# Finer probability signalling in attention, and a reordered attention and convolution tail on PE and DVE

A Trainium2 kernel in raw Bass, reviewed for correctness before it was run.

## The reference

~~~python
import jax, jax.numpy as jnp
from jax import lax
import numpy as np
import math
D_MODEL = 1024
BATCH = 1
SEQ = 256
DEPTH = 2
ATTN_HEADS = 8
ATTN_HEAD_DIM = 64
ATTN_WIDTH = ATTN_HEADS * ATTN_HEAD_DIM
IDX_HEADS = 4
IDX_HEAD_DIM = 64
MAX_TOPK = 256
Q_BLOCK = 128
HGRN_HEADS = 4
HGRN_KEY_DIM = 128
HGRN_VAL_DIM = 128
HGRN_F_WIDTH = HGRN_HEADS * HGRN_KEY_DIM
HGRN_WIDTH = HGRN_HEADS * HGRN_VAL_DIM
HGRN_CHUNK = 64
D_FF = -(-8 * D_MODEL // (3 * 256)) * 256
ROPE_THETA = 10000.0
EPS = 1e-6
IN_WIDTHS = (ATTN_WIDTH, ATTN_WIDTH, ATTN_WIDTH,
             IDX_HEADS * IDX_HEAD_DIM, IDX_HEAD_DIM, IDX_HEADS,
             HGRN_F_WIDTH, HGRN_F_WIDTH, HGRN_WIDTH, HGRN_WIDTH,
             D_MODEL, D_MODEL)
D_IN = sum(IN_WIDTHS)
def rmsnorm(x, g):
    xf = x.astype(jnp.float32)
    xf = xf * lax.rsqrt(jnp.mean(xf * xf, axis=-1, keepdims=True) + EPS)
    return xf.astype(x.dtype) * g
def rope_tables(positions, dim):
    inv = ROPE_THETA ** (-jnp.arange(0, dim, 2, dtype=jnp.float32) / dim)
    ang = positions.astype(jnp.float32)[..., None] * inv
    return jnp.cos(ang)[:, :, None, :], jnp.sin(ang)[:, :, None, :]
def apply_rope(x, cos, sin):
    half = x.shape[-1] // 2
    x1 = x[..., :half].astype(jnp.float32)
    x2 = x[..., half:].astype(jnp.float32)
    return jnp.concatenate([x1 * cos - x2 * sin, x2 * cos + x1 * sin], axis=-1).astype(x.dtype)
def dsa_attention(q, k, v, qi, ki, wi):
    B, T, H, Dh = q.shape
    topk = min(MAX_TOPK, T // 4)
    nb = T // Q_BLOCK
    scale = Dh ** -0.5
    key_pos = jnp.arange(T)
    ki32 = ki.astype(jnp.float32)
    gather = jax.vmap(lambda a, i: a[i])
    def to_blocks(a):
        return a.reshape((B, nb, Q_BLOCK) + a.shape[2:]).swapaxes(0, 1)
    def block_fn(args):
        qb, qib, wib, start = args
        qpos = start + jnp.arange(Q_BLOCK)
        visible = key_pos[None, :] <= qpos[:, None]
        rel = jax.nn.relu(jnp.einsum('bqhd,bsd->bqhs', qib.astype(jnp.float32), ki32))
        score = jnp.einsum('bqh,bqhs->bqs', wib.astype(jnp.float32), rel)
        score = jnp.where(visible[None], score, -jnp.inf)
        _, idx = lax.top_k(score, topk)
        k_sel = gather(k, idx).astype(jnp.float32)
        v_sel = gather(v, idx).astype(jnp.float32)
        logits = jnp.einsum('bqhd,bqkhd->bhqk', qb.astype(jnp.float32), k_sel) * scale
        valid = idx <= qpos[None, :, None]
        logits = jnp.where(valid[:, None], logits, -jnp.inf)
        p = jax.nn.softmax(logits, axis=-1)
        return jnp.einsum('bhqk,bqkhd->bqhd', p, v_sel).astype(q.dtype)
    starts = jnp.arange(nb) * Q_BLOCK
    out = lax.map(block_fn, (to_blocks(q), to_blocks(qi), to_blocks(wi), starts))
    return out.swapaxes(0, 1).reshape(B, T, H * Dh)
def hgrn2_chunked(q, k, v, log_f):
    B, T, H, dk = q.shape
    dv = v.shape[-1]
    C = HGRN_CHUNK
    nc = T // C
    def chunks(a):
        return a.reshape(B, nc, C, H, a.shape[-1]).transpose(1, 0, 3, 2, 4)
    b = jnp.cumsum(chunks(log_f), axis=3)
    causal = jnp.tril(jnp.ones((C, C), dtype=bool))
    def step(S, xs):
        qc, kc, vc, bc = xs
        inter = jnp.einsum('bhtd,bhde->bhte', qc * jnp.exp(bc), S)
        diff = bc[:, :, :, None, :] - bc[:, :, None, :, :]
        decay = jnp.exp(jnp.where(causal[:, :, None], diff, -jnp.inf))
        A = jnp.einsum('bhtd,bhsd,bhtsd->bhts', qc, kc, decay)
        intra = jnp.einsum('bhts,bhse->bhte', A, vc)
        b_last = bc[:, :, -1:, :]
        S = jnp.exp(b_last[:, :, 0, :])[..., None] * S + jnp.einsum(
            'bhsd,bhse->bhde', kc * jnp.exp(b_last - bc), vc)
        return S, inter + intra
    S0 = jnp.zeros((B, H, dk, dv), jnp.float32)
    _, o = lax.scan(step, S0, (chunks(q), chunks(k), chunks(v), b))
    return o.transpose(1, 0, 3, 2, 4).reshape(B, T, H, dv)
def first_inputs(seed: int = 0) -> dict:
    key = jax.random.key(seed)
    ks = jax.random.split(key, 16)
    f32 = jnp.float32
    x = jax.random.normal(ks[0], (BATCH, SEQ, D_MODEL), f32)
    offset = jax.random.randint(ks[1], (BATCH, 1), 0, 4096, dtype=jnp.int32)
    positions = offset + jnp.arange(SEQ, dtype=jnp.int32)[None, :]
    res_scale = (2 * DEPTH) ** -0.5
    w_in = jax.random.normal(ks[2], (DEPTH, D_MODEL, D_IN), f32) * D_MODEL ** -0.5
    w_proj_attn = jax.random.normal(ks[3], (DEPTH, ATTN_WIDTH, D_MODEL), f32) * ATTN_WIDTH ** -0.5
    w_proj_hgrn = jax.random.normal(ks[4], (DEPTH, HGRN_WIDTH, D_MODEL), f32) * HGRN_WIDTH ** -0.5
    w_out = jax.random.normal(ks[5], (DEPTH, D_MODEL, D_MODEL), f32) * D_MODEL ** -0.5 * res_scale
    norm_mix = 1.0 + 0.02 * jax.random.normal(ks[6], (DEPTH, D_MODEL), f32)
    norm_ffn = 1.0 + 0.02 * jax.random.normal(ks[7], (DEPTH, D_MODEL), f32)
    q_norm = 1.0 + 0.02 * jax.random.normal(ks[8], (DEPTH, ATTN_HEAD_DIM), f32)
    k_norm = 1.0 + 0.02 * jax.random.normal(ks[9], (DEPTH, ATTN_HEAD_DIM), f32)
    hgrn_norm = 1.0 + 0.02 * jax.random.normal(ks[10], (DEPTH, HGRN_VAL_DIM), f32)
    hgrn_lower_bound = 0.5 * jax.random.normal(ks[11], (DEPTH, HGRN_F_WIDTH), f32)
    w_ffn_in = jax.random.normal(ks[12], (DEPTH, D_MODEL, 2 * D_FF), f32) * D_MODEL ** -0.5
    w_ffn_out = jax.random.normal(ks[13], (DEPTH, D_FF, D_MODEL), f32) * D_FF ** -0.5 * res_scale
    return {"x": x, "positions": positions, "w_in": w_in, "w_proj_attn": w_proj_attn,
            "w_proj_hgrn": w_proj_hgrn, "w_out": w_out, "norm_mix": norm_mix, "norm_ffn": norm_ffn,
            "q_norm": q_norm, "k_norm": k_norm, "hgrn_norm": hgrn_norm,
            "hgrn_lower_bound": hgrn_lower_bound, "w_ffn_in": w_ffn_in, "w_ffn_out": w_ffn_out}
def first_block(x, positions, w_in, w_proj_attn, w_proj_hgrn, w_out, norm_mix, norm_ffn,
              q_norm, k_norm, hgrn_norm, hgrn_lower_bound, w_ffn_in, w_ffn_out):
    B, T, _ = x.shape
    cos, sin = rope_tables(positions, ATTN_HEAD_DIM)
    split_points = list(np.cumsum(IN_WIDTHS)[:-1])
    lb_all = jnp.cumsum(jax.nn.softmax(hgrn_lower_bound.astype(jnp.float32), axis=0), axis=0)
    lb_all = lb_all - lb_all[:1]
    for l in range(DEPTH):
        h = rmsnorm(x, norm_mix[l])
        proj = h @ w_in[l]
        aq, ak, av, iq, ik, iw, hq, hf, hi, hg, ga, gb = jnp.split(proj, split_points, axis=-1)
        aq = apply_rope(rmsnorm(aq.reshape(B, T, ATTN_HEADS, ATTN_HEAD_DIM), q_norm[l]), cos, sin)
        ak = apply_rope(rmsnorm(ak.reshape(B, T, ATTN_HEADS, ATTN_HEAD_DIM), k_norm[l]), cos, sin)
        av = av.reshape(B, T, ATTN_HEADS, ATTN_HEAD_DIM)
        iq = apply_rope(iq.reshape(B, T, IDX_HEADS, IDX_HEAD_DIM), cos, sin) * (IDX_HEAD_DIM ** -0.5)
        ik = apply_rope(ik[:, :, None, :], cos, sin)[:, :, 0, :]
        iw = iw * (IDX_HEADS ** -0.5)
        y_attn = dsa_attention(aq, ak, av, iq, ik, iw)
        lb = lb_all[l].reshape(HGRN_HEADS, HGRN_KEY_DIM)
        hf32 = hf.astype(jnp.float32).reshape(B, T, HGRN_HEADS, HGRN_KEY_DIM)
        log_f = jnp.logaddexp(jnp.log(lb), jnp.log1p(-lb) + jax.nn.log_sigmoid(hf32))
        k_in = -jnp.expm1(log_f)
        q_h = jax.nn.silu(hq.astype(jnp.float32)).reshape(B, T, HGRN_HEADS, HGRN_KEY_DIM)
        v_h = hi.astype(jnp.float32).reshape(B, T, HGRN_HEADS, HGRN_VAL_DIM)
        o = hgrn2_chunked(q_h, k_in, v_h, log_f).astype(x.dtype)
        o = rmsnorm(o, hgrn_norm[l]) * jax.nn.silu(hg.reshape(B, T, HGRN_HEADS, HGRN_VAL_DIM))
        y_hgrn = o.reshape(B, T, HGRN_WIDTH)
        merged = jax.nn.sigmoid(ga) * (y_attn @ w_proj_attn[l]) + jax.nn.sigmoid(gb) * (y_hgrn @ w_proj_hgrn[l])
        x = x + merged @ w_out[l]
        h = rmsnorm(x, norm_ffn[l])
        g, u = jnp.split(h @ w_ffn_in[l], 2, axis=-1)
        x = x + (jax.nn.silu(g) * u) @ w_ffn_out[l]
    return x
DEPTH_2 = 1
D_MIX = D_MODEL
ATTN_WIDTH_2 = D_MIX // 2
HEAD_DIM = 64
N_HEADS = ATTN_WIDTH_2 // HEAD_DIM
CONV_WIDTH = D_MIX - ATTN_WIDTH_2
CONV_GROUPS = CONV_WIDTH // HEAD_DIM
CONV_K = 31
D_IN_2 = 3 * ATTN_WIDTH_2 + N_HEADS + 2 * CONV_WIDTH
D_FF_2 = int(math.ceil((8 * D_MODEL / 3) / 256) * 256)
N_MOD = 6
def rms_norm(x, g):
    xf = x.astype(jnp.float32)
    y = xf * lax.rsqrt(jnp.mean(xf * xf, axis=-1, keepdims=True) + EPS)
    return (y * g.astype(jnp.float32)).astype(x.dtype)
def layer_norm(x, g, b):
    xf = x.astype(jnp.float32)
    mu = jnp.mean(xf, axis=-1, keepdims=True)
    var = jnp.mean(jnp.square(xf - mu), axis=-1, keepdims=True)
    y = (xf - mu) * lax.rsqrt(var + EPS)
    return (y * g.astype(jnp.float32) + b.astype(jnp.float32)).astype(x.dtype)
def fox_attention(q, k, v, log_f):
    B, S, H, Dh = q.shape
    nb = S // Q_BLOCK
    scale = Dh ** -0.5
    cum = jnp.cumsum(log_f, axis=1)
    cum_k = jnp.transpose(cum, (0, 2, 1))[:, :, None, :]
    q_blocks = jnp.transpose(q.reshape(B, nb, Q_BLOCK, H, Dh), (1, 0, 2, 3, 4))
    c_blocks = jnp.transpose(cum.reshape(B, nb, Q_BLOCK, H), (1, 0, 3, 2))
    k_pos = jnp.arange(S, dtype=jnp.int32)
    def one_block(args):
        i, q_blk, c_blk = args
        s = jnp.einsum('bqhd,bkhd->bhqk', q_blk, k).astype(jnp.float32) * scale
        s = s + c_blk[..., None] - cum_k
        q_pos = i * Q_BLOCK + jnp.arange(Q_BLOCK, dtype=jnp.int32)
        mask = k_pos[None, :] <= q_pos[:, None]
        s = jnp.where(mask[None, None], s, -jnp.inf)
        p = jax.nn.softmax(s, axis=-1)
        return jnp.einsum('bhqk,bkhd->bqhd', p.astype(v.dtype), v)
    outs = lax.map(one_block, (jnp.arange(nb, dtype=jnp.int32), q_blocks, c_blocks))
    return jnp.transpose(outs, (1, 0, 2, 3, 4)).reshape(B, S, H * Dh)
def causal_depthwise_conv(u, w, b):
    C = u.shape[-1]
    out = lax.conv_general_dilated(
        u, w[:, None, :].astype(u.dtype), window_strides=(1,), padding=((CONV_K - 1, 0),),
        dimension_numbers=('NWC', 'WIO', 'NWC'), feature_group_count=C)
    return out + b.astype(u.dtype)
def hybrid_mixer(h, w_in, b_f, conv_w, conv_b, conv_ln_g, conv_ln_b, w_o):
    B, S, _ = h.shape
    proj = h @ w_in
    splits = [ATTN_WIDTH_2, 2 * ATTN_WIDTH_2, 3 * ATTN_WIDTH_2, 3 * ATTN_WIDTH_2 + N_HEADS,
              3 * ATTN_WIDTH_2 + N_HEADS + CONV_WIDTH]
    q, k, v, f_logit, conv_val, conv_gate = jnp.split(proj, splits, axis=-1)
    q = q.reshape(B, S, N_HEADS, HEAD_DIM)
    k = k.reshape(B, S, N_HEADS, HEAD_DIM)
    v = v.reshape(B, S, N_HEADS, HEAD_DIM)
    log_f = jax.nn.log_sigmoid((f_logit + b_f).astype(jnp.float32))
    attn = fox_attention(q, k, v, log_f)
    u = conv_val * jax.nn.sigmoid(conv_gate)
    u = causal_depthwise_conv(u, conv_w, conv_b)
    u = jax.nn.silu(layer_norm(u, conv_ln_g, conv_ln_b))
    return jnp.concatenate([attn, u], axis=-1) @ w_o
def swiglu_ffn(h, w_ffn_in, w_ffn_out):
    g, u = jnp.split(h @ w_ffn_in, 2, axis=-1)
    return (jax.nn.silu(g) * u) @ w_ffn_out
def second_inputs(seed: int = 0) -> dict:
    key = jax.random.key(seed)
    ks = jax.random.split(key, 24)
    f32 = jnp.float32
    L, D = DEPTH_2, D_MODEL
    def nrm(k, shape, s):
        return jax.random.normal(k, shape, f32) * s
    x = jax.random.normal(ks[0], (BATCH, SEQ, D), f32)
    c = jax.random.normal(ks[1], (BATCH, D), f32)
    w_in = jnp.concatenate([
        nrm(ks[2], (L, D, 3 * ATTN_WIDTH_2), D ** -0.5),
        nrm(ks[3], (L, D, N_HEADS), 0.5 * D ** -0.5),
        nrm(ks[4], (L, D, 2 * CONV_WIDTH), D ** -0.5),
    ], axis=-1)
    b_f = 2.5 + 0.5 * jax.random.normal(ks[5], (L, N_HEADS), f32)
    conv_w = nrm(ks[6], (L, CONV_K, CONV_WIDTH), CONV_K ** -0.5)
    conv_b = nrm(ks[7], (L, CONV_WIDTH), 0.01)
    conv_ln_g = 1.0 + nrm(ks[8], (L, CONV_WIDTH), 0.05)
    conv_ln_b = nrm(ks[9], (L, CONV_WIDTH), 0.01)
    w_o = nrm(ks[10], (L, D_MIX, D), D_MIX ** -0.5)
    w_ffn_in = nrm(ks[11], (L, D, 2 * D_FF_2), D ** -0.5)
    w_ffn_out = nrm(ks[12], (L, D_FF_2, D), D_FF_2 ** -0.5)
    mix_pre_g = 1.0 + nrm(ks[13], (L, D), 0.05)
    mix_post_g = 1.0 + nrm(ks[14], (L, D), 0.05)
    ffn_pre_g = 1.0 + nrm(ks[15], (L, D), 0.05)
    ffn_post_g = 1.0 + nrm(ks[16], (L, D), 0.05)
    ada_w = nrm(ks[17], (L, D, N_MOD * D), 0.5 * D ** -0.5)
    ada_b = nrm(ks[18], (L, N_MOD * D), 0.01)
    return {"x": x, "c": c, "w_in": w_in, "b_f": b_f, "conv_w": conv_w, "conv_b": conv_b,
            "conv_ln_g": conv_ln_g, "conv_ln_b": conv_ln_b, "w_o": w_o,
            "w_ffn_in": w_ffn_in, "w_ffn_out": w_ffn_out,
            "mix_pre_g": mix_pre_g, "mix_post_g": mix_post_g,
            "ffn_pre_g": ffn_pre_g, "ffn_post_g": ffn_post_g,
            "ada_w": ada_w, "ada_b": ada_b}
def second_block(x, c, w_in, b_f, conv_w, conv_b, conv_ln_g, conv_ln_b, w_o,
              w_ffn_in, w_ffn_out, mix_pre_g, mix_post_g, ffn_pre_g, ffn_post_g,
              ada_w, ada_b):
    c_act = jax.nn.silu(c)
    for i in range(DEPTH_2):
        mod = c_act @ ada_w[i] + ada_b[i]
        sh1, sc1, g1, sh2, sc2, g2 = [m[:, None, :] for m in jnp.split(mod, N_MOD, axis=-1)]
        h = rms_norm(x, mix_pre_g[i]) * (1.0 + sc1) + sh1
        y = hybrid_mixer(h, w_in[i], b_f[i], conv_w[i], conv_b[i], conv_ln_g[i], conv_ln_b[i], w_o[i])
        x = x + g1 * rms_norm(y, mix_post_g[i])
        h = rms_norm(x, ffn_pre_g[i]) * (1.0 + sc2) + sh2
        y = swiglu_ffn(h, w_ffn_in[i], w_ffn_out[i])
        x = x + g2 * rms_norm(y, ffn_post_g[i])
    return x
def setup_inputs(seed=0):
    out = dict(first_inputs(seed))
    for name, value in second_inputs(seed + 1).items():
        if name != "x":
            out[name + "_2"] = value
    return out
def reference(
    x, positions, w_in, w_proj_attn, w_proj_hgrn, w_out, norm_mix, norm_ffn, q_norm, k_norm,
    hgrn_norm, hgrn_lower_bound, w_ffn_in, w_ffn_out, c_2, w_in_2, b_f_2, conv_w_2, conv_b_2,
    conv_ln_g_2, conv_ln_b_2, w_o_2, w_ffn_in_2, w_ffn_out_2, mix_pre_g_2, mix_post_g_2,
    ffn_pre_g_2, ffn_post_g_2, ada_w_2, ada_b_2,
):
    x = first_block(
        x, positions, w_in, w_proj_attn, w_proj_hgrn, w_out, norm_mix, norm_ffn, q_norm, k_norm,
        hgrn_norm, hgrn_lower_bound, w_ffn_in, w_ffn_out,
    )
    return second_block(
        x, c_2, w_in_2, b_f_2, conv_w_2, conv_b_2, conv_ln_g_2, conv_ln_b_2, w_o_2, w_ffn_in_2,
        w_ffn_out_2, mix_pre_g_2, mix_post_g_2, ffn_pre_g_2, ffn_post_g_2, ada_w_2, ada_b_2,
    )
_drawn_inputs = setup_inputs
def setup_inputs(seed=0):
    import zlib
    import numpy as np
    out = dict(_drawn_inputs(seed))
    spreads = {}
    factors = {'norm_mix': 4.07,
     'norm_ffn': 4.4,
     'q_norm': 8.0,
     'k_norm': 8.0,
     'hgrn_norm': 8.0,
     'hgrn_lower_bound': 6.234,
     'conv_b_2': 64.0,
     'conv_ln_g_2': 37.312,
     'conv_ln_b_2': 200.0,
     'mix_pre_g_2': 13.019,
     'mix_post_g_2': 34.224,
     'ffn_pre_g_2': 27.312,
     'ffn_post_g_2': 36.6,
     'ada_b_2': 4.0}
    for name, (base, spread) in spreads.items():
        noise = np.random.default_rng([zlib.crc32(name.encode()), seed]).standard_normal(out[name].shape)
        drawn = base * np.exp(spread * noise) if base else spread * noise
        out[name] = __import__('jax').numpy.asarray(drawn.astype(out[name].dtype))
    for name, factor in factors.items():
        out[name] = (out[name] * factor).astype(out[name].dtype)
    return out
~~~

## The kernel before

This version passed the check below.

Parts that the change does not touch are left out, as marked.

~~~python
import math
from contextlib import ExitStack
import numpy as np
import concourse.bass as bass
from concourse import mybir
F32 = mybir.dt.float32
F32R = mybir.dt.float32r
I32 = mybir.dt.int32
U8 = mybir.dt.uint8
ALU = mybir.AluOpType
ACT = mybir.ActivationFunctionType
AX = mybir.AxisListType.X
P = 128
D = 1024
T = 256
NT = T // P
KC = D // P
DH = 64
H = 8
IH = 4
TOPK = 64
RH = 4
CH = 64
FF = 2816
FS = FF // 256
CONV_K = 31
CONV_PE = 23
SCALE = DH ** -0.5
EPS = 1e-6
NEG = -1e30
TAKEN = -3e38
LEVELS = (1, 2, 4, 8, 16, 32, 64)
LEVEL_BANK = (2, 3, 1, 2, 3, 0, 1, 2)
RAW = 6
SPL = 3
UC = 256
COLS = {}
# ... lines 38 to 41 left out
NPAR = sum(n for _, n in COLS.values())
CCOLS = {"ident": (0, 128), "vis": (128, 256), "inv": (384, 32), "eps": (416, 1)}
NCON = 417
W_AQ, W_AK, W_AV, W_IQ, W_IK, W_HQ, W_HF, W_HI, W_HG, W_GA, W_GB = (
    0, 512, 1024, 1536, 1792, 1860, 2372, 2884, 3396, 3908, 4932)
IKW = DH + IH
V_Q, V_K, V_V, V_F, V_VAL, V_GATE = 0, 512, 1024, 1536, 1544, 2056
PADW = T + CONV_K - 1
# ... lines 50 to 78 left out
UNITS = plan_units()
U0 = {b: min(n for n, u in enumerate(UNITS) if u[1] == b) for b in range(3)}
UOUT = {b: min(n for n, u in enumerate(UNITS) if u[0] in ("out", "tout") and u[1] == b) for b in range(3)}
UFF = {b: min(n for n, u in enumerate(UNITS) if u[:2] == ("gate", b)) for b in range(3)}
ADA_LAYER = 12
ADA_STEP = (1, 2, 3, 3, 4, 5, 5, 6, 6, 7, 8, 8)
ADA_STEPS = sorted(set(ADA_STEP))
ADA_GROUPS = [[j for j in range(ADA_LAYER) if ADA_STEP[j] == i] for i in ADA_STEPS]
ADA_AFTER = {UFF[b] + n: ADA_LAYER * b + j for b in range(2)
# ... lines 88 to 90 left out
LANDED = []
# ... lines 92 to 97 left out
NTH_NORM = {1: 0, 3: 1, 4: 2, 5: 3}
# ... lines 99 to 135 left out
BANKS, MOD_FREE = plan_banks()
def build(nc, a, out):
# ... lines 138 to 185 left out
    AT = at("AT", [P, RH, 3, P], F32, 167)
# ... lines 187 to 261 left out
    S = [nc.alloc_psum_tensor(f"stream{i}", [P, 512], F32)[:] for i in range(4)]
    A = [nc.alloc_psum_tensor(f"steps{i}", [P, 512], F32)[:] for i in range(4)]
# ... lines 264 to 276 left out
            self.last = (self.sem, self.count)
            return self.sem, 1
        def mark(self, event):
            event.seen += 1
            self.last = (event.sem, event.seen)
            return event.sem, 1
    landed = [sem(f"raw_landed{i}") for i in range(RAW)]
    ada_landed = [sem(f"ada_landed{i}") for i in range(2)]
    split_hi, split_lo, unit_done = sem("split_hi"), sem("split_lo"), sem("unit_done")
    def lo_at(m):
        return split_lo, m + 1
    ada_summed, ada_done = sem("ada_summed"), sem("ada_done")
    evac = {"act": sem("evac_by_act"), "dve": sem("evac_by_dve")}
    x_in = [sem(f"x_in{j}") for j in range(4)]
    gains_in, par_in, masks_in, out_done = sem("gains_in"), sem("params_in"), sem("masks_in"), sem("out_done")
    ones_set, cact_set = Event("ones_set"), Event("cact_set")
    rope_arg, rope_trig, lb_exp, lb_set, lb_max = (Event(n) for n in ("rope_arg", "rope_trig", "lb_exp", "lb_set", "lb_max"))
    n_sq, n_ms, n_rs, n_hn, n_hi, n_lo = (Event(n, k) for n, k in (
        ("norm_squares", 4), ("norm_sum", 1), ("norm_rstd", 1), ("norm_out", 4), ("norm_hi", 4), ("norm_lo", 4)))
    n_fold, p_fold = Event("norm_squares_folded", 4), Event("post_squares_folded", 4)
    p_sq, p_ms, p_rs = Event("post_squares", 4), Event("post_sum"), Event("post_rstd")
    x_hi, x_lo, n_rt, rt_set = Event("x_gained_hi", 4), Event("x_gained_lo", 4), Event("rstd_turned"), Event("rstd_of_token_set")
    sg_silu, d_part = Event("gate_silu_set", 2), Event("down_part", 3)
    x_new = Event("x_updated", 4)
    y_copied = Event("y2_copied", 4)
    x2_new = Event("x2_updated", 4)
    g_diag, g_row, g_set = Event("gain_diagonals_set"), Event("gain_rows", 2), Event("gain_rows_set", 2)
    x_turned, x_set, o_sq2, o_rs2 = Event("x_turned", 4), Event("x_tm_set", 4), Event("out_squares", 4), Event("out_rstd", 2)
    x_scaled, x_sq2, x_ms2 = Event("x_tm_scaled_by_act", 2), Event("x_tm_squares"), Event("x_tm_mean_squares")
    p_part, x_rs, x_norm, h_turned = Event("out_part", 3), Event("x_tm_rstd"), Event("x_tm_normed_set", 2), Event("h_turned", 4)
    ada_hi, ada_lo = sem("ada_hi"), sem("ada_lo")
    ada_read = Event("modulation_read", len(ADA_GROUPS))
    evac["mod"] = ada_read.sem
    gains_set, ones_rounded = Event("gains_set"), Event("ones_rounded")
    sh_hi, sh_lo, v_sig, g_silu = (Event(n) for n in ("shift_hi", "shift_lo", "value_gate_set", "shifted_silu_set"))
    i_rot, i_t, iT_set = Event("index_rotated", 2), Event("index_transposed", 2), Event("index_T_set", 2)
    s_mm, s_relu, s_used, s_sel = (Event(n, k) for n, k in (
        ("score_products", 2), ("score_relu", 2), ("relu_used", 2), ("selected", 2)))
    qk_sq, qk_ss, qk_rs, qk_rot, qk_t, qkT_set = (Event(n, k) for n, k in (
        ("qk_squares", 2), ("qk_sums", 2), ("qk_rstd", 2), ("qk_rotated", 2), ("qk_transposed", 4), ("qkT_set", 4)))
    a_lg, a_mx, a_ex, a_pt, a_pte, a_pv, a_y, a_yt, a_hi, a_lo = (Event(n, k) for n, k in (
        ("logits", 8), ("row_max_set", 2), ("probs_set", 2), ("probs_transposed", 6), ("probsT_set", 6),
        ("attended", 2), ("y_scaled", 2), ("y_transposed", 2), ("ya_hi_set", 2), ("ya_lo_set", 2)))
    r_k, r_m, r_lv, r_o, r_sq, r_var, r_rs, r_y, r_hi, r_lo, r_free, r_copy = (
        Event(n, k) for n, k in (
            ("keys_set", 1), ("decayed", 8),
            ("pair_products", 10), ("recurrence_out", 2), ("o_squares", 2), ("o_sum", 2), ("o_rstd", 2),
            ("yh_set", 1), ("yh_hi_set", 1), ("yh_lo_set", 1), ("pairs_taken", 5), ("blocks_copied", 3)))
    k_long, k_pack = Event("keys_decayed", 6), Event("keys_packed", 7)
    flip_set = Event("reversed_ident_set")
    r_back, r_back_set = Event("values_turned_back"), Event("values_reversed")
    r_diag, m_half = Event("diagonals_taken", 2), Event("merge_half", 2)
    g_sig, g_scaled = Event("gates_set", 2), Event("gates_scaled", 3)
    f_act, q_act, hg_act = Event("forget_set", 2), Event("hgrn_q_set", 2), Event("hgrn_gate_set", 2)
    g_mix, g_hi, g_lo = Event("mixed", 4), Event("mixed_hi", 4), Event("mixed_lo", 4)
    y_pv, y_y, y_yt, y_hi, y_lo = (Event("second_" + n, 2) for n in ("attended", "y_scaled", "y_transposed", "ya_hi_set", "ya_lo_set"))
    f_gu, f_hi, f_lo = Event("gu_set", FS), Event("gu_hi_set", FS), Event("gu_lo_set", FS)
    evac["gu"] = f_gu.sem
    c_diag, c_tap = Event("diagonals_set", 3), Event("last_chunk_summed")
    h_first, h_first_hi = Event("third_first_normed"), Event("third_first_hi")
    c_fold2 = Event("conv_squares_folded")
    c_rows, v_set = Event("cum_rows_set"), Event("values_set")
    c_f, c_cum, c_fold, c_ms, c_mu, c_cen, c_sq, c_var, c_rs, c_aff, c_act, c_hi, c_lo = (
        Event(n, k) for n, k in (
            ("f_parts", 1), ("cum_set", 1), ("conv_folded", 1), ("conv_sum", 1), ("conv_mean", 1),
            ("conv_centred", 1), ("conv_squares", 1), ("conv_var", 1), ("conv_rstd", 1), ("conv_affine", 4),
            ("conv_silu", 4), ("conv_hi_set", 4), ("conv_lo_set", 4)))
    def name_of(m):
        return UNITS[m][2]
    def unit(b, name):
        return next(m for m, u in enumerate(UNITS) if u[1] == b and u[2] == name and u[0] in ("tm", "tw", "fm"))
    def ncols(m):
        return {"down": UC, "merge": UC, "tout": UC}.get(UNITS[m][0], UNITS[m][4])
    def held(m):
        return 2048 if UNITS[m][0] in ("down", "merge", "tout") else (4 if UNITS[m][0] == "tw" else KC) * ncols(m)
    def bank(m, i=0):
        return S[BANKS[m][0][i]]
    def evacuated(m):
        return evac[evac_engine(UNITS[m])], BANKS[m][2]
    HEAD_ORDER = (0, 2, 1, 3, 4, 6, 5, 7)
    conv_bank = bank(UOUT[2] + 3)
    turn_bank = [bank(UOUT[2] + j) for j in range(3)]
    y_bank = [A[1], turn_bank[0]]
# ... lines 360 to 425 left out
    def _(pe):
# ... lines 427 to 564 left out
        def norm_sum(ni):
            for j in range(4):
                pe.wait_ge(*n_fold.at(ni, j))
                mm = pe.matmul(A[0][:, 0:T], ones, hn[:, 2 * j, :], start=j == 0, stop=j == 3)
            mm.then_inc(n_ms.sem, 1)
        def square_sum(ni, j):
            pe.wait_ge(*n_sq.at(ni, j))
            for k in (2 * j, 2 * j + 1):
                mm = pe.matmul(A[0][:, 0:T], ones, hn[:, k, :], start=k == 0, stop=k == KC - 1)
            if j == 3:
                mm.then_inc(n_ms.sem, 1)
        def normed(ni, pairs=range(4)):
            return {2 * j: [n_lo.at(NTH_NORM[ni], j)] for j in pairs}
        def gained(ni, pairs=range(4)):
            return {2 * j: [x_lo.at(ni, j)] for j in pairs}
        def transposes(dst_banks, src, ev, chunks):
            for c in range(chunks):
                for t in range(NT):
                    mm = pe.transpose(dst_banks[c // 2][:, T * (c % 2) + P * t:T * (c % 2) + P * t + P],
                                      src[:, t, P * c:P * c + P], ident)
                if c % 2 == 1 or chunks == 1:
                    mm.then_inc(ev.sem, 1)
        def attend(b, qt, free):
            n_s = P * (qt + 1)
            qs = slice(P * qt, P * qt + P)
            B = A
            for x in free:
                pe.wait_ge(*x)
            for n, h in enumerate(HEAD_ORDER):
                if (b, qt, n) == (2, 1, 4):
                    yield
                    pe.wait_ge(*a_lo.at(2, 0))
                o = DH * (h % 2)
                dst = logit_bank(B, h)[:, 0:n_s]
                if b == 2:
                    mm = pe.matmul(dst, qa[0:DH + H, h, qs], ka[0:DH + H, h, 0:n_s], start=True, stop=True)
                else:
                    mm = pe.matmul(dst, qT[o:o + DH, h // 2, qs], kT[o:o + DH, h // 2, 0:n_s], start=True, stop=True)
                if n % 2:
                    mm.then_inc(a_lg.sem, 1)
            yield
            pe.wait_ge(*a_ex.at(b, qt))
            n_t = 0
            for h in range(H):
                for s in range(qt + 1):
                    mm = pe.transpose(B[n_t // 4][:, P * (n_t % 4):P * (n_t % 4) + P], pr[:, h, P * s:P * s + P], ident)
                    n_t += 1
                    if n_t % 4 == 0:
                        mm.then_inc(a_pt.sem, 1)
            yield
            if (b, qt) == (2, 1):
                for half in range(2):
                    for h in range(4 * half, 4 * half + 4):
                        if h % 2 == 0:
                            pe.wait_ge(*a_pte.at(b, 2 + h // 2))
                        for s in range(2):
                            mm = pe.matmul(B[2 * half][:, DH * (h - 4 * half):DH * (h - 4 * half) + DH], prT[:, h, s, :],
                                           v[:, s, DH * h:DH * h + DH], start=s == 0, stop=s == 1)
                    mm.then_inc(y_pv.sem, 1)
                for half in range(2):
                    yield
                    if half:
                        for e, n in BANKS[UOUT[2]][1]:
                            pe.wait_ge(evac[e], n)
                    pe.wait_ge(*y_y.at(0, half))
                    for c in range(2):
                        mm = pe.transpose(y_bank[half][:, P * c:P * c + P],
                                          ytm[:, 1, 256 * half + P * c:256 * half + P * c + P], ident)
                    mm.then_inc(y_yt.sem, 1)
                yield
                return
            pv = B[2] if qt == 0 else B[0]
            for h in range(H):
                if h % (4 // (qt + 1)) == 0:
                    pe.wait_ge(*a_pte.at(b, (0, 2)[qt] + h // (4 // (qt + 1))))
                for s in range(qt + 1):
                    mm = pe.matmul(pv[:, DH * h:DH * h + DH], prT[:, h, s, :], v[:, s, DH * h:DH * h + DH],
                                   start=s == 0, stop=s == qt)
            mm.then_inc(a_pv.sem, 1)
            yield
            pe.wait_ge(*a_y.at(b, qt))
            dst = B[3] if qt == 0 else B[1]
            for c in range(4):
                mm = pe.transpose(dst[:, P * c:P * c + P], ytm[:, qt, P * c:P * c + P], ident)
            mm.then_inc(a_yt.sem, 1)
            yield
# ... lines 651 to 851 left out
            stream(2)
            stream(1, {2 * j: [g_lo.at(b, j)] for j in range(4)})
            stream(3)
            feed_forward(b)
        pe.wait_ge(*ones_set.at(0))
        mixer(0)
        mixer(1)
        pe.wait_ge(*sh_lo.at(0))
        stream(1, gained(4))
        norm_sum(4)
        stream(1)
        pe.wait_ge(*n_rs.at(4))
        turn_x(0)
        turn_x(1)
        stream(1, normed(4))
        turn_x(2)
        turn_x(3)
        stream(6)
        pe.wait_ge(*c_rows.at(0))
        pe.wait_ge(*x_set.upto(0))
        first = attend(2, 0, [evacuated(unit(2, "k1"))])
        second = attend(2, 1, [a_pte.at(2, 1)])
        taps = last_chunk()
        next(first)
        stream(1)
        next(first)
        stream(1)
        next(second)
        pe.wait_ge(*evacuated(unit(2, "v1")))
        next(first)
        next(taps)
        next(first)
        next(taps)
        next(second)
        next(taps)
        next(second)
        next(second)
        pe.wait_ge(*c_fold.at(0))
        mm = pe.matmul(conv_bank[:, T:2 * T], ones, hn2[:, 0, :], start=True, stop=True)
        mm.then_inc(c_ms.sem, 1)
        next(second)
        pe.wait_ge(*c_fold2.at(0))
        mm = pe.matmul(conv_bank[:, 0:T], ones, scr[:, 0, :], start=True, stop=True)
        mm.then_inc(c_var.sem, 1)
        next(second)
        stream(2)
        gain_rows(0)
        stream(2)
        gain_rows(1)
        feed_forward(2)
    @block.scalar
    def _(act):
        lane = Lane("act_lane")
        cur = [0]
        act.dma_start(par, a["params"]).then_inc(gains_in, 16)
        load_x(act, 0)
        load_x(act, 2)
        act.preload_act_table_set("natural_log_exp_and_others")
        def f(out_, in_, func, **kw):
            return act.activation(out_, in_, func, **kw)
        def split(m):
            if m >= len(UNITS):
                return
            act.wait_ge(landed[m % RAW], LANDED[m])
            if m >= SPL:
                act.wait_ge(unit_done, m - SPL + 1)
            n = held(m)
            f(wh[m % SPL][:, 0:n], raw[m % RAW][:, 0:n], ACT.Copy).then_inc(split_hi, 1)
        def step():
            cur[0] += 1
        def split_ahead():
            split(cur[0] - 1 + SPL)
        def tick(n=1):
            for _ in range(n):
                step()
                split_ahead()
        def here():
            return cur[0] - 1
        def emptied():
            lane.last = (evac["act"], BANKS[here()][2])
            return evac["act"], 1
        def unit_in(m=None):
            act.wait_ge(unit_done, (here() if m is None else m) + 1)
        def b2(m):
            return bank(m).rearrange("p (c t) -> p c t", c=2)
        def rstd(dst, src, n, ev_in, ev_out, load=True):
            if load:
# ... lines 939 to 1000 left out
            out_factor(1)
            for j in range(4):
                x_squares(j)
            act.wait_ge(*x_ms2.at(0))
            f(rs_x, rest_x, ACT.Ln, scale=1.0 / D, bias=eps).then_inc(*lane.step())
            act.wait_ge(*lane.last)
            f(rs_x, rs_x, ACT.Exp, scale=-0.5).then_inc(*lane.mark(x_rs))
            act.wait_ge(*lane.last)
            for j in (2, 3):
                f(xn[:, j, :], x_tm[:, j, :], ACT.Copy, scale=rs_x[:, 1:2]).then_inc(*lane.mark(x_scaled))
            for j in range(4):
                if j == 2:
                    act.wait_ge(*h_turned.at(0, 2))
                    for k in (4, 5):
                        f(hn2[:, k, :], A[2][:, T * (k % 2):T * (k % 2) + T], ACT.Identity, scale=gain[:, 1, k:k + 1],
                          bias=mod[:, 3, k:k + 1]).then_inc(*lane.step())
                    act.wait_ge(*lane.last)
                else:
                    if j == 0:
                        act.wait_ge(*h_first.at(0))
                        f(hh[:, 0, :], hn2[:, 0, :], ACT.Copy).then_inc(*lane.mark(h_first_hi))
                    act.wait_ge(*n_hn.at(NTH_NORM[5], j if j < 2 else 2))
                    if j == 0:
                        f(hh[:, 1, :], hn2[:, 1, :], ACT.Copy).then_inc(*lane.mark(n_hi))
                        continue
                f(hh[:, 2 * j:2 * j + 2, :], hn2[:, 2 * j:2 * j + 2, :], ACT.Copy).then_inc(*lane.mark(n_hi))
            rows_in(1)
        def final_out():
            act.preload_act_table_set("natural_log_exp_and_others")
            for j in range(4):
                out_squares(j, d_part.at(2, j) if j < 3 else (unit_done, len(UNITS)))
                if j % 2:
                    out_factor(j // 2)
        def attend(b, qt):
            n_s = P * (qt + 1)
            B = A
            act.wait_ge(*a_mx.at(b, qt))
            for h in range(H):
                scale = qsc[:, H * qt + h:H * qt + h + 1] if b < 2 else SCALE
                ins = f(pr[:, h, 0:n_s], pr[:, h, 0:n_s], ACT.Exp, scale=scale, bias=mx[:, qt, h:h + 1],
                        accum_out=den[:, qt, h:h + 1])
                if h == H - 1:
                    ins.then_inc(*lane.mark(a_ex))
                else:
                    ins.then_inc(*lane.step())
            yield
            n_b = 2 * (qt + 1)
            for i in range(n_b):
                act.wait_ge(*a_pt.at(b, (0, 2)[qt] + i))
                if qt == 0:
                    dst = prT[:, 4 * i:4 * i + 4, 0, :]
                else:
                    dst = prT[:, 2 * i:2 * i + 2, :, :].rearrange("p h s q -> p (h s) q")
                f(dst, B[i].rearrange("p (n q) -> p n q", n=4), ACT.Copy).then_inc(*lane.mark(a_pte))
            yield
            if (b, qt) == (2, 1):
                for half in range(2):
                    act.wait_ge(*y_yt.at(0, half))
                    f(ya_h[:, 2 * half:2 * half + 2, P:2 * P], y_bank[half][:, 0:256].rearrange("p (c q) -> p c q", c=2), ACT.Copy)\
                        .then_inc(*lane.mark(y_hi))
                yield
                return
            act.wait_ge(*a_yt.at(b, qt))
            src = (B[3] if qt == 0 else B[1]).rearrange("p (c q) -> p c q", c=4)
            f(ya_h[:, :, P * qt:P * qt + P], src, ACT.Copy).then_inc(*lane.mark(a_hi))
            yield
        def feed_forward(b):
            if b < 2:
                f(ones_r, ones, ACT.Copy).then_inc(*lane.mark(ones_rounded))
            for i in range(FS):
                tick()
                if scaled_after(UNITS[here()]):
                    if i == 0:
                        rstd(rs, A[0][:, 0:T], D, n_ms.at(2 * b + 1), n_rs)
                    act.wait_ge(*evacuated(here()))
                    f(sg[i % 2], sg[i % 2], ACT.Silu).then_inc(*lane.mark(sg_silu))
                    if i == 0:
                        normed_hi(2 * b + 1)
                else:
                    unit_in()
                    if i >= 2:
                        act.wait_ge(*f_gu.at(b, i - 2))
                    f(sg[i % 2], bank(here()), ACT.Silu).then_inc(*emptied())
# ... lines 1084 to 1387 left out
    def _(dve):
# ... lines 1389 to 1521 left out
                w = iwh[:, qt, h:h + 1]
                if h == 0:
                    ts_(sc, rel[:, h, 0:n_s], w, None, ALU.mult).then_inc(*lane.step())
                else:
                    dve.wait_ge(*lane.last)
                    ins = stt(sc, rel[:, h, 0:n_s], w, sc, ALU.mult, ALU.add)
                    ins.then_inc(*lane.mark(s_used)) if h == IH - 1 else ins.then_inc(*lane.step())
            dve.wait_ge(*lane.last)
            stt(sc, seen, -NEG, sc, ALU.add, ALU.add).then_inc(*lane.step())
            chosen = lane.last
            for r in range(TOPK // 8):
                dve.wait_ge(*chosen)
                dve.max(top8, sc).then_inc(*lane.step())
                dve.wait_ge(*lane.last)
                dve.match_replace(sc, top8, sc, TAKEN).then_inc(*lane.step())
                chosen = lane.last
                if r == 3:
                    yield
            dve.wait_ge(*lane.last)
            ts_(sel[:, qt, 0:n_s], sc, TAKEN, None, ALU.is_equal).then_inc(*lane.step())
            dve.wait_ge(*lane.last)
            stt(sel[:, qt, 0:n_s], sel[:, qt, 0:n_s], -NEG, seen, ALU.mult, ALU.add).then_inc(*lane.mark(s_sel))
            yield
        def attend(b, qt, bias):
            n_s = P * (qt + 1)
            B = A
            if qt:
                dve.wait_ge(*a_pt.at(b, 1))
            for n, h in enumerate(HEAD_ORDER):
                if (b, qt, n) == (2, 1, 4):
                    yield
                if n % 2 == 0:
                    dve.wait_ge(*a_lg.at(b, 4 * qt + n // 2))
                dve.tensor_tensor_reduce(pr[:, h, 0:n_s], logit_bank(B, h)[:, 0:n_s], bias,
                                            1.0, TAKEN, ALU.add, ALU.max, mx[:, qt, h:h + 1]).then_inc(*lane.step())
            dve.wait_ge(*lane.last)
            if b < 2:
                stt(mx[:, qt, :], mx[:, qt, :], -1.0, qsc[:, H * qt:H * qt + H], ALU.mult, ALU.mult).then_inc(*lane.mark(a_mx))
            else:
                ts_(mx[:, qt, :], mx[:, qt, :], -SCALE, None, ALU.mult).then_inc(*lane.mark(a_mx))
            yield
            dve.wait_ge(*a_ex.at(b, qt))
            dve.reciprocal(den[:, qt, :], den[:, qt, :]).then_inc(*lane.step())
            dve.wait_ge(*lane.last)
            if (b, qt) != (2, 1):
                dve.wait_ge(*a_pv.at(b, qt))
            if (b, qt) == (2, 1):
                for half in range(2):
                    dve.wait_ge(*y_pv.at(0, half))
                    hs = slice(4 * half, 4 * half + 4)
                    tt(ytm[:, 1, 256 * half:256 * half + 256].rearrange("p (h d) -> p h d", h=4),
                       B[2 * half][:, 0:256].rearrange("p (h d) -> p h d", h=4),
                       den[:, 1, hs].unsqueeze(2).broadcast_to([P, 4, DH]), ALU.mult).then_inc(*lane.mark(y_y))
                    yield
                for half in range(2):
                    dve.wait_ge(*y_hi.at(0, half))
                    tt(ya_l[:, 2 * half:2 * half + 2, P:2 * P], y_bank[half][:, 0:256].rearrange("p (c q) -> p c q", c=2),
                       ya_h[:, 2 * half:2 * half + 2, P:2 * P].bitcast(F32), ALU.subtract).then_inc(*lane.mark(y_lo))
                yield
                return
            pv = B[2] if qt == 0 else B[0]
            tt(ytm[:, qt, :].rearrange("p (h d) -> p h d", h=H), pv.rearrange("p (h d) -> p h d", h=H),
                      den[:, qt, :].unsqueeze(2).broadcast_to([P, H, DH]), ALU.mult).then_inc(*lane.mark(a_y))
            yield
            dve.wait_ge(*a_hi.at(b, qt))
            src = (B[3] if qt == 0 else B[1]).rearrange("p (c q) -> p c q", c=4)
            qs = slice(P * qt, P * qt + P)
            tt(ya_l[:, :, qs], src, ya_h[:, :, qs].bitcast(F32), ALU.subtract).then_inc(*lane.mark(a_lo))
            yield
        def halves(ap, h):
            v_ = ap.rearrange("p c (n two h) -> p c n two h", two=2, h=h)
            return v_[:, :, :, 0, :], v_[:, :, :, 1, :]
        def longer_blocks(i):
            first, second = halves(blk[i], 1)
            tt(blk[i + 1].unsqueeze(3), first, second, ALU.mult).then_inc(*lane.step())
        def longer_decay(b, i):
            h = 2 ** i
            n = P // (2 * h)
            first = halves(blk[i], 1)[0]
            ahead = blk[i][:, :, 0:P >> i][:, :, 1::2]
            behind = blk[i][:, :, P >> i:T >> i][:, :, 1::2][:, :, ::-1]
            q2 = halves(qp, h)[1]
            k1, k2 = halves(hk[:, 0], h)[0], halves(hk[:, 1], h)[1]
# ... lines 1605 to 1669 left out
        def mixer(b):
# ... lines 1671 to 1709 left out
            tick()
            next(chosen[1])
            tick()
            first, second = attend(b, 0, sel[:, 0, 0:P]), attend(b, 1, sel[:, 1, :])
            dve.wait_ge(*s_sel.at(b, 0))
            def scaled_tick(dst, by=rs):
                step()
                scaled_evac(dst, by)
                split_ahead()
            step()
            scaled_evac(scr[:, 0:2, :])
            step()
            scaled_evac(scr[:, 2:4, :])
            next(first)
            split_ahead((1,))
            next(chosen[1])
            split_ahead()
            scaled_tick(hq[:, 0:2, :])
            dve.wait_ge(*f_act.at(b, 1))
            if b == 0:
                dve.wait_ge(*lb_set.at(0))
            for c in range(RH):
                ts_(scr[:, c, :], scr[:, c, :], oml[:, b, c:c + 1], lbs[:, b, c:c + 1], ALU.mult, ALU.add).then_inc(*lane.step())
            wide = oml[:, b, :].unsqueeze(2).broadcast_to([P, RH, P])
            tt(hk[:, 0], hkn[:, :, 0:P], wide, ALU.mult).then_inc(*lane.step())
            tt(hk[:, 1], hkn[:, :, P:T][:, :, ::-1], wide, ALU.mult).then_inc(*lane.mark(r_k))
            dve.tensor_copy(rs_kept, rs).then_inc(*lane.step())
            scaled_tick(hq[:, 2:4, :])
            next(first)
            scaled_tick(hg[:, 0:2, :])
            next(first)
            dve.wait_ge(*s_sel.at(b, 1))
            step()
            scaled_evac(hg[:, 2:4, :])
            next(second)
            split_ahead()
            scaled_tick(ga[:, 0:2, :])
            scaled_tick(ga[:, 2:4, :])
            next(second)
            tick()
            dve.wait_ge(*q_act.at(b, 1))
            for g in range(2):
                gs = slice(2 * g, 2 * g + 2)
                tt(qp[:, gs, :], hq[:, gs, :], scr[:, gs, :], ALU.mult).then_inc(*(lane.mark(r_m) if g else lane.step()))
            longer_blocks(0)
            tt(flip, ident[:, ::-1], ones, ALU.mult).then_inc(*lane.mark(flip_set))
            next(second)
            tick()
            for t in range(NT):
                dve.wait_ge(*r_lv.at(b, t))
                tt(AT[:, :, t, :], A[t].rearrange("p (c q) -> p c q", c=RH),
                   (flip if t else ident).unsqueeze(1).broadcast_to([P, RH, P]), ALU.mult).then_inc(*lane.mark(r_diag))
            for i in range(7):
                dve.wait_ge(*lane.last)
                longer_decay(b, i)
                if i < 6:
                    longer_blocks(i + 1)
                if i < 5:
                    take(b, i)
                if i % 2:
                    tick()
            wide_rs = rs_kept.unsqueeze(1).broadcast_to([P, 4, T])
            dve.wait_ge(*evacuated(unit(b, "ga3")))
            tt(ga[:, 4:8, :], ga[:, 4:8, :], wide_rs, ALU.mult).then_inc(*lane.mark(g_scaled))
            tick()
            dve.wait_ge(*evacuated(unit(b, "gb1")))
            tt(gb[:, 0:4, :], gb[:, 0:4, :], wide_rs, ALU.mult).then_inc(*lane.mark(g_scaled))
            scaled_tick(gb[:, 4:6, :], rs_kept)
            for i in range(2):
                dve.wait_ge(*r_rs.at(b, i))
                for c in range(2 * i, 2 * i + 2):
                    stt(scr[:, c, :], A[2 + i][:, T * (c % 2):T * (c % 2) + T], pc("hgrn_norm", b),
                           rso[:, c, :], ALU.mult, ALU.mult).then_inc(*lane.step())
            dve.wait_ge(*lane.last)
            dve.wait_ge(*hg_act.at(b, 1))
            tt(scr, scr, hg, ALU.mult).then_inc(*lane.mark(r_y))
            dve.wait_ge(*r_hi.at(b))
            tt(yh_l, scr, yh_h.bitcast(F32), ALU.subtract).then_inc(*lane.mark(r_lo))
            step()
            dve.wait_ge(*evacuated(here()))
            tt(gb[:, 6:8, :], gb[:, 6:8, :], rs_kept.unsqueeze(1).broadcast_to([P, 2, T]), ALU.mult).then_inc(*lane.mark(g_scaled))
            split_ahead()
            dve.wait_ge(*g_sig.upto(b))
            def gate_a(j):
                tt(mixa[j % 2], bank(UOUT[b] - 4 + j, 0), ga[:, 2 * j:2 * j + 2, :].rearrange("p c t -> p (c t)"), ALU.mult)\
                    .then_inc(*lane.step())
            for j in range(2):
                dve.wait_ge(*m_half.at(b, j))
# ... lines 1798 to 1944 left out
        tick()
        conv(range(10, 16), (0, 1))
        tick()
        unit_in()
        dve.wait_ge(*evacuated(here() - 1))
        tt(upad[:, 2:4, CONV_K - 1:PADW], bank(here()).rearrange("p (c t) -> p c t", c=2), sgate, ALU.mult)\
            .then_inc(*emptied())
        conv(range(16, 20), (0, 1))
        tick()
        conv(range(20, 24), (0, 1))
        tick()
        conv(range(24, 28), (0, 1))
        tick()
        first, second = (attend(2, qt, vis[:, T - P * (qt + 1):T]) for qt in range(NT))
        next(first)
        conv(range(28, CONV_K), (0, 1))
        conv(range(0, 18), (2,))
        next(second)
        next(first)
        conv(range(18, 22), (2,))
        next(first)
        next(second)
        conv(range(22, CONV_PE), (2,))
        dve.wait_ge(*lane.last)
        conv(range(CONV_PE, CONV_K), (2, 3))
        step()
        split_ahead()
        dve.wait_ge(*lane.last)
        tt(hn2[:, 0, :], cv[:, 0, :], cv[:, 1, :], ALU.add).then_inc(*lane.step())
        dve.wait_ge(*lane.last)
        tt(hn2[:, 0, :], hn2[:, 0, :], cv[:, 2, :], ALU.add).then_inc(*lane.step())
        dve.wait_ge(*lane.last)
        dve.wait_ge(*c_tap.at(0))
        tt(cv[:, 3, :], conv_bank[:, 0:T], cv[:, 3, :], ALU.add).then_inc(*lane.step())
        dve.wait_ge(*lane.last)
        tt(hn2[:, 0, :], hn2[:, 0, :], cv[:, 3, :], ALU.add).then_inc(*lane.mark(c_fold))
        step()
        split_ahead()
        step()
        dve.wait_ge(*c_mu.at(0))
        tt(cv, cv, rs.unsqueeze(1).broadcast_to([P, 4, T]), ALU.subtract).then_inc(*lane.mark(c_cen))
        next(second)
        dve.wait_ge(*c_sq.at(0))
        tt(scr[:, 0:2, :], scr[:, 0:2, :], scr[:, 2:4, :], ALU.add).then_inc(*lane.step())
        dve.wait_ge(*lane.last)
        tt(scr[:, 0, :], scr[:, 0, :], scr[:, 1, :], ALU.add).then_inc(*lane.mark(c_fold2))
        next(second)
        next(second)
        split_ahead()
        dve.wait_ge(*c_rs.at(0))
        for c in range(4):
            stt(cv[:, c, :], cv[:, c, :], pc("ln_g", c), rs, ALU.mult, ALU.mult).then_inc(*lane.mark(c_aff))
        for c in range(4):
            dve.wait_ge(*c_hi.at(0, c))
            tt(yc_l[:, c, :], cv[:, c, :], yc_h[:, c, :].bitcast(F32), ALU.subtract).then_inc(*lane.mark(c_lo))
        def gained_out(i, j):
            dve.wait_ge(*g_set.at(i, j % 2))
            dve.wait_ge(*o_sq2.at(i, j))
            tt(yg[:, j, :], A[j], gain_row[i][:, j % 2, :], ALU.mult).then_inc(*lane.step())
            return lane.last
        def finished(i, j, gained):
            dve.wait_ge(*o_rs2.at(i, j // 2))
            dve.wait_ge(*gained)
            stt(x_tm[:, j, :], yg[:, j, :], rs_t[:, j // 2:j // 2 + 1], x_tm[:, j, :], ALU.mult, ALU.add)\
                .then_inc(*lane.mark(x2_new))
        tick(2)
        step()
        dve.wait_ge(*x_set.upto(0))
        parts = [gained_out(0, 0), gained_out(0, 1)]
        for j in range(2):
            finished(0, j, parts[j])
        parts += [gained_out(0, 2), gained_out(0, 3)]
        for j in range(2, 4):
            finished(0, j, parts[j])
        dve.wait_ge(*x_sq2.at(0))
        tt(rest_x, sum_x[:, 0:4:2], sum_x[:, 1:4:2], ALU.add).then_inc(*lane.mark(x_ms2))
        dve.wait_ge(*x_rs.at(0))
        for j in range(2):
            ts_(xn[:, j, :], x_tm[:, j, :], rs_x[:, 0:1], None, ALU.mult).then_inc(*lane.mark(x_norm))
        def affine(j):
            dve.wait_ge(*h_turned.at(0, j))
            for k in (2 * j, 2 * j + 1):
                ins = ts_(hn2[:, k, :], A[j][:, T * (k % 2):T * (k % 2) + T], gain[:, 1, k:k + 1], mod[:, 3, k:k + 1],
                          ALU.mult, ALU.add)
                ins.then_inc(*(lane.mark(n_hn) if k % 2 else lane.step() if j else lane.mark(h_first)))
        def low(j):
            dve.wait_ge(*n_hi.at(NTH_NORM[5], j))
            tt(hl[:, 2 * j:2 * j + 2, :], hn2[:, 2 * j:2 * j + 2, :], hh[:, 2 * j:2 * j + 2, :].bitcast(F32), ALU.subtract)\
                .then_inc(*lane.mark(n_lo))
# ... lines 2034 to 2073 left out
_WEIGHTS = ["w_in", "w_proj_attn", "w_proj_hgrn", "w_out", "w_ffn_in", "w_ffn_out", "w_in_2", "w_o_2",
            "w_ffn_in_2", "w_ffn_out_2", "ada_w_2"]
def kernel(**inputs):
# ... lines 2077 to 2092 left out
    aps = {k: nc.dram_tensor("in_" + k, x.shape, mybir.dt.from_np(x.dtype), kind="ExternalInput").ap()
           for k, x in arrays.items()}
    out = nc.dram_tensor("out", (T, D), F32, kind="ExternalOutput").ap()
# ... lines 2096 to 2099 left out
~~~

## The change

The softmax exponentials now signal after every two heads instead of once per query tile, so TensorE can transpose the first heads' probabilities while ScalarE still works on later ones. In the third block the last attention output is finished before the convolution's variance sum, and the first output-projection unit is streamed while that sum is being prepared. In the first two blocks the low half of the second tile's attention output is taken before the recurrence's scaled queries are formed, which frees its PSUM bank sooner.

~~~diff
--- before.py
+++ after.py
@@ -314,9 +314,9 @@
         ("score_products", 2), ("score_relu", 2), ("relu_used", 2), ("selected", 2)))
     qk_sq, qk_ss, qk_rs, qk_rot, qk_t, qkT_set = (Event(n, k) for n, k in (
         ("qk_squares", 2), ("qk_sums", 2), ("qk_rstd", 2), ("qk_rotated", 2), ("qk_transposed", 4), ("qkT_set", 4)))
     a_lg, a_mx, a_ex, a_pt, a_pte, a_pv, a_y, a_yt, a_hi, a_lo = (Event(n, k) for n, k in (
-        ("logits", 8), ("row_max_set", 2), ("probs_set", 2), ("probs_transposed", 6), ("probsT_set", 6),
+        ("logits", 8), ("row_max_set", 2), ("probs_set", 8), ("probs_transposed", 6), ("probsT_set", 6),
         ("attended", 2), ("y_scaled", 2), ("y_transposed", 2), ("ya_hi_set", 2), ("ya_lo_set", 2)))
     r_k, r_m, r_lv, r_o, r_sq, r_var, r_rs, r_y, r_hi, r_lo, r_free, r_copy = (
         Event(n, k) for n, k in (
             ("keys_set", 1), ("decayed", 8),
@@ -602,11 +602,12 @@
                     mm = pe.matmul(dst, qT[o:o + DH, h // 2, qs], kT[o:o + DH, h // 2, 0:n_s], start=True, stop=True)
                 if n % 2:
                     mm.then_inc(a_lg.sem, 1)
             yield
-            pe.wait_ge(*a_ex.at(b, qt))
             n_t = 0
             for h in range(H):
+                if h % 2 == 0:
+                    pe.wait_ge(*a_ex.at(b, 4 * qt + h // 2))
                 for s in range(qt + 1):
                     mm = pe.transpose(B[n_t // 4][:, P * (n_t % 4):P * (n_t % 4) + P], pr[:, h, P * s:P * s + P], ident)
                     n_t += 1
                     if n_t % 4 == 0:
@@ -889,13 +890,14 @@
         pe.wait_ge(*c_fold.at(0))
         mm = pe.matmul(conv_bank[:, T:2 * T], ones, hn2[:, 0, :], start=True, stop=True)
         mm.then_inc(c_ms.sem, 1)
         next(second)
+        next(second)
+        stream(1)
         pe.wait_ge(*c_fold2.at(0))
         mm = pe.matmul(conv_bank[:, 0:T], ones, scr[:, 0, :], start=True, stop=True)
         mm.then_inc(c_var.sem, 1)
-        next(second)
-        stream(2)
+        stream(1)
         gain_rows(0)
         stream(2)
         gain_rows(1)
         feed_forward(2)
@@ -1038,9 +1040,9 @@
             for h in range(H):
                 scale = qsc[:, H * qt + h:H * qt + h + 1] if b < 2 else SCALE
                 ins = f(pr[:, h, 0:n_s], pr[:, h, 0:n_s], ACT.Exp, scale=scale, bias=mx[:, qt, h:h + 1],
                         accum_out=den[:, qt, h:h + 1])
-                if h == H - 1:
+                if h % 2:
                     ins.then_inc(*lane.mark(a_ex))
                 else:
                     ins.then_inc(*lane.step())
             yield
@@ -1559,9 +1561,9 @@
                 stt(mx[:, qt, :], mx[:, qt, :], -1.0, qsc[:, H * qt:H * qt + H], ALU.mult, ALU.mult).then_inc(*lane.mark(a_mx))
             else:
                 ts_(mx[:, qt, :], mx[:, qt, :], -SCALE, None, ALU.mult).then_inc(*lane.mark(a_mx))
             yield
-            dve.wait_ge(*a_ex.at(b, qt))
+            dve.wait_ge(*a_ex.at(b, 4 * qt + 3))
             dve.reciprocal(den[:, qt, :], den[:, qt, :]).then_inc(*lane.step())
             dve.wait_ge(*lane.last)
             if (b, qt) != (2, 1):
                 dve.wait_ge(*a_pv.at(b, qt))
@@ -1747,14 +1749,14 @@
             scaled_tick(ga[:, 2:4, :])
             next(second)
             tick()
             dve.wait_ge(*q_act.at(b, 1))
+            next(second)
             for g in range(2):
                 gs = slice(2 * g, 2 * g + 2)
                 tt(qp[:, gs, :], hq[:, gs, :], scr[:, gs, :], ALU.mult).then_inc(*(lane.mark(r_m) if g else lane.step()))
             longer_blocks(0)
             tt(flip, ident[:, ::-1], ones, ALU.mult).then_inc(*lane.mark(flip_set))
-            next(second)
             tick()
             for t in range(NT):
                 dve.wait_ge(*r_lv.at(b, t))
                 tt(AT[:, :, t, :], A[t].rearrange("p (c q) -> p c q", c=RH),
@@ -1982,15 +1984,14 @@
         split_ahead()
         step()
         dve.wait_ge(*c_mu.at(0))
         tt(cv, cv, rs.unsqueeze(1).broadcast_to([P, 4, T]), ALU.subtract).then_inc(*lane.mark(c_cen))
-        next(second)
+        for _ in range(3):
+            next(second)
         dve.wait_ge(*c_sq.at(0))
         tt(scr[:, 0:2, :], scr[:, 0:2, :], scr[:, 2:4, :], ALU.add).then_inc(*lane.step())
         dve.wait_ge(*lane.last)
         tt(scr[:, 0, :], scr[:, 0, :], scr[:, 1, :], ALU.add).then_inc(*lane.mark(c_fold2))
-        next(second)
-        next(second)
         split_ahead()
         dve.wait_ge(*c_rs.at(0))
         for c in range(4):
             stt(cv[:, c, :], cv[:, c, :], pc("ln_g", c), rs, ALU.mult, ALU.mult).then_inc(*lane.mark(c_aff))
~~~

## The check

The check is the build for the chip, then a run in the instruction-level simulator with its race detector on. The run must end, and the outputs must be finite and agree with the reference within bounds. The ways it can end:

A. it passes
B. a data race: two accesses to the same memory (SBUF, PSUM or DRAM) that nothing orders, a PSUM bank conflict among them
C. a semaphore race: a wait that different increments can meet, or an increment or clear that is not ordered with a wait and can change what the wait sees
D. deadlock or hang: instructions wait on each other for ever, whether the build finds the cycle, the simulator stops, or the run times out
E. NaN or inf turns up in an output or on the way
F. wrong values: finite, but they differ from the reference by more than the check allows
G. a read of memory that was never written or still holds another tile's data, or an access out of bounds
H. the build refuses the kernel: no space, an operand or instruction that the hardware rules do not allow, or a check of the builder such as low-precision accumulation
I. the chip stops the program with an error

## The review, before the run

**Counts of `a_ex`.** The event grows from 2 to 8 per block. ScalarE marks it when `h % 2`, so four times per `attend` and eight per block. TensorE waits `a_ex.at(b, 4 * qt + h // 2)`: 0..3 for tile 0 and 4..7 for tile 1. VectorE waits `4 * qt + 3`, the last pair, before `reciprocal(den)`, so all eight accumulator columns are in. The even head carries only `lane.step()`, but the odd head's completion covers it in ScalarE order, as head 7 covered all eight before.

**PSUM under the early transposes.** Logits sit in `A`, and the transposes overwrite `A`. The first exponential waits `a_mx`, which VectorE marks after its last logit read, so the first pair's signal already frees every logit bank. For tile 1 a pair fills exactly one bank (four transposes). `a_pt` still counts 2 and 4, and ScalarE reads bank i only after its `a_pt`. Safe.

**Reuse of `pr`.** Tile 1 rewrites it after `a_pt.at(b, 1)`, unchanged.

**Third-block tail, TensorE.** The fifth and sixth `next(second)` are the two y transposes; the sixth waits earlier bank tenants and `y_y.at(0, 1)`. VectorE now issues both `y_y` marks before waiting for `c_sq`, so TensorE is fed. The moved `stream(1)` should be the first two attention chunks into `A`, since `y_lo` comes in matching halves. `A[0]` and `A[2]` are free by `y_y`, `A[1]` by `y_lo` half 0, and `A[3]` by the last `a_pte`. A column-major unit would need the convolution and would hang, but three `out_part` marks plus a final `unit_done` suggest accumulation over K.

**Third-block tail, VectorE against ScalarE.** VectorE now needs both `y_hi` before it can mark `c_fold2`. The chain is `y_y` → `y_yt` → `y_hi` → `y_lo` → `c_fold2` → `c_var` → `c_rs`. It has no cycle provided ScalarE copies `y_hi` before waiting on `c_var`. That order is in code not shown. The old VectorE order (`y_lo` before the `c_rs` wait) fits it, and old dependencies already forced `c_sq` before `y_hi`. If ScalarE computed `c_rs` first, this version would hang.

**Variance bank.** `c_var` reuses the half of `conv_bank` that held the last taps. VectorE read that before `c_fold`, and `c_fold2` → `c_sq` → `c_cen` → `c_mu` orders the mean's read. Safe.

**Mixer, VectorE.** The third `next(second)` now precedes `qp`. It waits `a_hi.at(b, 1)`, which needs the y transposes fed by `a_y`, already marked. It hangs if TensorE waits `r_m` or `flip_set` before those transposes, which is unlikely because attention owns the banks first. `qp` reads `scr`, covered by the `lane.last` wait after the reciprocal.

**Least trusted place.** `flip` is written with `mark(flip_set)` and read by the same engine in the `AT` product for `t == 1`, with no direct wait. This same-engine read after write on VectorE needs a semaphore wait or an explicit drain; the Trainium skill, "VectorE: DVE Perf Modes", reports Vector reads directly after a Vector write, with no semaphore, that came back stale. Before, `a_lo` followed `flip`, so a TensorE wait on `a_lo.at(b, 1)` for bank `A[1]`, returned through `r_lv`, could cover it. Now `a_lo` precedes `flip`, and `r_m` also precedes it. The order holds if TensorE waits `flip_set` before the second diagonal product. The event exists for TensorE's turning of the values, so such a wait is plausible, but its position is not shown.

**Numerics and shapes.** Same operations and operands, no new buffers, no new reads of unwritten memory.

Chances: A 0.61, B 0.18, C 0.02, D 0.14, E 0.01, F 0.02, G 0.01, H 0.01, I 0.00.

Forecast: A

## The result

The version failed with a data race.

~~~text
RaceCondition: Single-core race (core 0)
READ(reversed_ident_78) without proper synchronization with prior op WRITE(reversed_ident_78) which is DVE instruction #199, but this READ is only synchronized with DVE instructions through #195.
Prior Instruction I-11349 : DVE TensorTensor out=[dt.float32@reversed_ident_78_set:[[128, 128], [1, 128]]] in=[dt.float32@consts_176_set+127:[[417, 128], [-1, 128]], dt.float32@ones_179_set:[[128, 128], [1, 128]]] op=AluOpType.mult  update:S[reversed_ident_set]++1
Current Instruction I-11356 : DVE TensorTensor wait:S[pair_products]>=2 out=[dt.float32@AT_109_set+128:[[1536, 128], [384, 4], [1, 128]]] in=[dt.float32@steps1_set:[[512, 128], [1, 512]], dt.float32@reversed_ident_78_set:[[128, 128], [0, 4], [1, 128]]] op=AluOpType.mult  update:S[diagonals_taken]++1
~~~

## The repair

A later version passed the same check. Against the failing version:

~~~diff
--- before.py
+++ after.py
@@ -1751,18 +1751,19 @@
             tick()
             dve.wait_ge(*q_act.at(b, 1))
             next(second)
             for g in range(2):
                 gs = slice(2 * g, 2 * g + 2)
                 tt(qp[:, gs, :], hq[:, gs, :], scr[:, gs, :], ALU.mult).then_inc(*(lane.mark(r_m) if g else lane.step()))
             longer_blocks(0)
             tt(flip, ident[:, ::-1], ones, ALU.mult).then_inc(*lane.mark(flip_set))
             tick()
+            dve.wait_ge(*flip_set.at(b))
             for t in range(NT):
                 dve.wait_ge(*r_lv.at(b, t))
                 tt(AT[:, :, t, :], A[t].rearrange("p (c q) -> p c q", c=RH),
                    (flip if t else ident).unsqueeze(1).broadcast_to([P, RH, P]), ALU.mult).then_inc(*lane.mark(r_diag))
             for i in range(7):
                 dve.wait_ge(*lane.last)
                 longer_decay(b, i)
                 if i < 6:
                     longer_blocks(i + 1)
~~~

## Why

**The fault.** Two of the printed DVE instructions touch `flip`. The write is `tt(flip, ident[:, ::-1], ones, ALU.mult)`, marked `flip_set`. The read is the second `AT` product, which takes `(flip if t else ident)`. The shown DVE code has no wait on `flip_set` between them. The only waits it shows there are on `r_lv.at(b, t)`, which TensorE raises, plus whatever `tick()` waits for.

The message fits block 0, trip t = 1. The output is `AT_109_set+128`, the second of the 128-wide slots of `AT`. The wait is `S[pair_products]>=2`, which is `r_lv.at(0, 1)`. The source is `steps1_set`, that is `A[1]`.

**The arithmetic.** The write is DVE instruction #199. Counting back in the changed order:

- #199 is `flip`
- #198 is the one product in `longer_blocks(0)`
- #197 is `qp` for g = 1, marked `r_m`
- #196 is `qp` for g = 0
- #195 is the `ya_l` subtraction inside the moved `next(second)`, marked `a_lo`

The read is "only synchronized with DVE instructions through #195". So what reaches the reader through the semaphores is the knowledge that `a_lo` has fired, and nothing later. That fits the buffers: tile 1's attention leaves its transposed y in `B[1]`, which is `A[1]`, and DVE's last read of it is the `a_lo` subtraction. A TensorE write of pair products into `A[1]` has to follow `a_lo`. It need not follow `flip`.

In the version before, `next(second)` stood after the `flip` line. By the same count `flip` would be #198 and `a_lo` #199. A chain that reaches `a_lo` therefore also covered `flip`, with no line saying so. Moving `next(second)` above the `qp` loop put `a_lo` ahead of `flip` and took that cover away.

**The repair.** One line does it: `dve.wait_ge(*flip_set.at(b))`, after `tick()` and before the loop over t. DVE now waits for the increment that its own `flip` instruction raises, so the write is finished before either `AT` product is issued. `flip_set` counts one per block, so each block waits for its own write. The wait cannot hang on itself, because `flip` stands earlier in the same queue. This cures the race, since the dependency is now ordered directly. It no longer depends on which attention step happens to come later.

**What is unrelated.** The repair changes nothing else, and the repaired version passed. So the finer `a_ex` counts, the reordered third-block tail on TensorE and DVE, and the earlier `next(second)` itself are all sound under this check. Moving `next(second)` back would restore the old cover, but the dependency would stay implicit.

**Not settled.** TensorE's lines for the pair products are not printed. That the edge goes through a wait on `a_lo` is inferred from the count and the bank. The count assumes that each printed DVE operation takes one number. The run stopped at the report for block 0. Whether block 1 would report the same is not run.

## On a chip

The order is missing on the chip too: the Trainium skill, "VectorE: DVE Perf Modes", reports two kinds of Vector read directly after a Vector write, with no semaphore, that came back stale on trn2, and says that one intervening DVE op removed it. Here the `t == 0` product stands between the write and the read, so wrong values are unlikely by that measurement, though it is an observation and not a guarantee. No chip run is shown.

## The review in hindsight

The review named the cause and chose another letter. Its "Least trusted place" gives the unprotected write and read of `flip`, says that `a_lo` used to follow `flip`, and says that both `a_lo` and `r_m` now precede it. That is the mechanism the tool reported.

The step that went wrong is the last one: "The event exists for TensorE's turning of the values, so such a wait is plausible, but its position is not shown." It assumed that TensorE waits for `flip_set` early enough, before the second pair product.

The shown code spoke against that. DVE multiplies by `flip` after TensorE's product is made, so the pair product has no need of `flip` and TensorE no reason to wait for it there. The events `r_back` and `r_back_set` suggest, by their names, that turning the values back is a separate step. DVE code elsewhere guards such reads with `dve.wait_ge(*lane.last)`, and this read has no such line. Having found a dependency whose only visible cover the diff removes, the review should have given B more than 0.18.

Its reading of the `a_ex` counts and the banks, and its expectation that the reordering would not hang, were borne out by the repaired version's pass.

## What to carry to other kernels

When an instruction is moved within one engine's queue, list the semaphores it raises and ask which earlier writes were covered only because it came after them. Count the queue positions before and after the move: of that queue, a wait on an increment covers at most what stands at or before it. Under this check a VectorE read of what VectorE wrote needs a wait or an explicit drain that orders it, even with other instructions between. A direct wait on the producer, kept behind it in the queue, does not depend on where other instructions are moved, as a borrowed one can.
